# A change to a kernel

A Trainium2 kernel in raw Bass. Each change is traced through the code before it is run; then its result is given, and at the end why.

## The inputs

From the reference program:

~~~python
D_MODEL = 1024
BATCH = 1
SEQ = 256
DEPTH = 2
M_HEADS = 4
M_HEAD_DIM = 256
M_WIDTH = M_HEADS * M_HEAD_DIM
M_CHUNK = 128
CONV_WIDTH = 5
ATT_SLOTS = 8
ATT_HEAD_DIM = 64
ATT_PATTERNS = ((128, 1), (512, 4), (2048, 16))
N_PATTERNS = 3
ATT_HEADS = ATT_SLOTS * N_PATTERNS
ATT_WIDTH = ATT_HEADS * ATT_HEAD_DIM
ATT_OUT = ATT_SLOTS * ATT_HEAD_DIM
D_FF = -(-8 * D_MODEL // (3 * 256)) * 256
DN_ALPHA = (2 * DEPTH) ** 0.25
DN_BETA = (8 * DEPTH) ** -0.25
LN_EPS = 1e-5
NEG = -1e30
IN_SECTIONS = (2 * M_WIDTH, M_WIDTH, M_WIDTH, 4 * M_HEADS, 3 * ATT_WIDTH, 2 * D_MODEL)
N_IN = sum(IN_SECTIONS)
CTX_LEN = 256
GRID_W = 64
N_MIXERS = 4
MLP_HIDDEN = 4 * D_MODEL
N_MOD = 6
NORM_EPS = 1e-6
NEG_INF = -1e30
ATTN_HEADS = 16
ATTN_KV_HEADS = 4
ATTN_GROUP = ATTN_HEADS // ATTN_KV_HEADS
HEAD_DIM = D_MODEL // ATTN_HEADS
WINDOW = 128
ATTN_BLOCK = 128
ROPE_BASE = 10000.0
ROPE_AXIS_DIM = HEAD_DIM // 2
ROPE_FREQS = ROPE_AXIS_DIM // 2
GLA_HEADS = 4
GLA_VAL_DIM = D_MODEL
def setup_inputs(seed=0):
    out = dict(first_inputs(seed))
    for name, value in second_inputs(seed + 1).items():
        if name != "x":
            out[name + "_2"] = value
    return out
def setup_inputs(seed=0):
    import zlib
    import numpy as np
    out = dict(_drawn_inputs(seed))
    spreads = {}
    factors = {'conv_w': 5.326,
     'conv_b': 58.199,
     'gn_w': 8.0,
     'b_ada': 5.21,
     'g_pre_mix_2': 4.575,
     'g_post_mix_2': 6.206,
     'g_pre_mlp_2': 6.005,
     'g_post_mlp_2': 6.824,
     'attn_sink_2': 8.0,
     'gla_gate_bias_2': 3.632,
     'gla_g_norm_2': 40.021}
    for name, (base, spread) in spreads.items():
        noise = np.random.default_rng([zlib.crc32(name.encode()), seed]).standard_normal(out[name].shape)
        drawn = base * np.exp(spread * noise) if base else spread * noise
        out[name] = jnp.asarray(drawn.astype(out[name].dtype))
    for name, factor in factors.items():
        out[name] = (out[name] * factor).astype(out[name].dtype)
    return out
~~~

## The kernel

This version passes the check below. Parts that the changes do not touch are left out, as marked.

~~~python
import concourse.bass as bass
import concourse.mybir as mybir
import numpy as np
from contextlib import ExitStack
F32 = mybir.dt.float32
ALU = mybir.AluOpType
ACT = mybir.ActivationFunctionType
AX = mybir.AxisListType
P = 128
D = 1024
KD = D // P
T = 256
NT = T // P
DEPTH = 2
# ... lines 15 to 20 left out
M_WIDTH = M_HEADS * M_DIM
TAPS = 5
SLOTS, A_DIM, PATTERNS = 8, 64, ((128, 1), (512, 4), (2048, 16))
NPAT = len(PATTERNS)
A_WIDTH = NPAT * SLOTS * A_DIM
A_OUT = SLOTS * A_DIM
# ... lines 27 to 31 left out
COL_A = COL_GATE + 4 * M_HEADS
COL_GB = COL_A + 3 * A_WIDTH
RES = 2
SLOPES = np.exp2(-8.0 * np.arange(1, NPAT * SLOTS + 1, dtype=np.float32) / (NPAT * SLOTS)).astype(np.float32).reshape(NPAT, SLOTS)
RING = 7
ORDER = (1, 2, 4, 5, 7, 6, 3)
# ... lines 38 to 40 left out
KH = KD // 2
# ... lines 42 to 47 left out
WIDE = KH * PW
HEADS_PER_ADA = 4
ADA_TAIL = list(range(20, 24))
ADA_NEXT = list(range(8))
# ... lines 52 to 57 stand in the diff
    out += [("w_in", 0, KD, PW * i, PW) for i in range(4)]
    out += [("w_in", 0, KD, COL_A + PW * i, PW) for i in range(6)]
    out += [("w_in", 0, KD, COL_A + 2 * A_WIDTH + PW * i, PW) for i in range(3)]
    for i in range(2):
        out += [("w_in", 0, KD, COL_GB + PW * i, PW), ("w_in", 0, KD, COL_GB + D + PW * i, PW),
                ("w_a", 0, KD, PW * i, PW), ("w_b", 0, A_OUT // P, PW * i, PW)]
# ... lines 64 to 71 left out
HEADS, KV, HD = 16, 4, 64
# ... lines 73 to 85 left out
def half_panels():
    return [(l, w, k0 + h, half_of(k), c0, cols) for l, w, k0, k, c0, cols in PANELS for h in range(0, k, half_of(k))]
# ... lines 88 to 112 left out
def first_constants():
# ... lines 114 to 124 left out
    for tt in range(NT):
        rows = tc[tt * P:tt * P + P]
# ... lines 127 to 136 left out
    at, out = 0, {}
# ... lines 138 to 143 left out
M, ARENA = memory([("RING", RING * KH * PW), ("ADAW", ADA_SLOTS * 2 * CK), ("CROW", 3 * CK),
                   ("SMALL", SMALL2), ("CST", max(NCST, 2 * P + 3 * KH * T)),
                   ("ADAC", 6 * KD), ("ADACX", 6 * KD), ("COLS", 3 * KD), ("GROW", 2 * D),
                   ("H", NT * D), ("PAR", NPAR),
                   ("STAT", 32), ("GATE", 288), ("UT", KD * T), ("QK", 16 * T), ("SIG", KD * T), ("AQ", 12 * T),
                   ("AK", 12 * T), ("VM", NT * M_WIDTH), ("VA", NT * A_WIDTH), ("WORK", 12 * T)])
# ... lines 150 to 154 left out
STAGES = [*(f"layer {l}" for l in range(DEPTH)), "attn", "gla"]
# ... lines 156 to 161 left out
class Progress:
# ... lines 163 to 165 left out
    def step(self, name=None):
        self.count += 1
        if name is not None:
            self.marks[Progress.phase, self.engine, name] = self.count
        return 1
    def drained(self, key):
        if key is None:
            return self.step()
        self.marks[Progress.phase, "drainer", key] = self.engine
        return self.step(key + " drained")
    def at(self, name):
        return self.marks.get((Progress.phase, self.engine, name), 1)
# ... lines 178 to 183 left out
    def of(self, phase, name):
        return self.marks.get((phase, self.engine, name), 1)
def program(nc, a, out, marks):
    with ExitStack() as ctx:
        def sem(name):
            return ctx.enter_context(nc.semaphore(name))
        arena = ctx.enter_context(nc.sbuf_tensor("arena", [P, ARENA], F32))
        banks = [ctx.enter_context(nc.psum_tensor(f"bank{i}", [P, 512], F32)) for i in range(8)]
        pe_of, act_of, dve_of = ({s: sem(f"{e}_done {s}") for s in STAGES} for e in ("pe", "act", "dve"))
        rows1_in, rows2_in = sem("rows1_in"), sem("rows2_in")
        panel_in = [sem(f"panel{i}_in") for i in range(RING)]
        panels_free = sem("panels_free")
        ada_in = [sem(f"ada{i}_in") for i in range(ADA_SLOTS)]
        start_in = [sem(f"start{ft}_in") for ft in range(KD)]
        ada_free = sem("ada_free")
        cst_in, out_done = sem("cst_in"), sem("out_done")
# ... lines 200 to 205 stand in the diff
        small_in, par2_in = sem("small_in"), sem("par2_in")
        row_out, row_in = sem("row_out"), sem("row_in")
        decay_out, decay_in = sem("decay_out"), sem("decay_in")
        gate_rows = nc.dram_tensor("gate_rows", (len(GATE_ROWS), D), F32).ap()
        decay_rows = nc.dram_tensor("decay_rows", (DEPTH, 4 * PW), F32).ap()
        PE, AC, DV = (Progress(n, marks) for n in ("pe", "act", "dve"))
        def area(start, *shape):
            n = int(np.prod(shape))
            v = arena[:, start:start + n]
            if len(shape) == 1:
                return v
            names = "abcd"[:len(shape)]
            return v.rearrange(f"p ({' '.join(names)}) -> p {' '.join(names)}", **dict(zip(names, shape)))
        ring = area(M["RING"], RING, KH, PW)
# ... lines 220 to 242 left out
        UT = area(M["UT"], KD, T)
        QK = area(M["QK"], 16, T)
        SIG = area(M["SIG"], KD, T)
# ... lines 246 to 248 left out
        VM = area(M["VM"], NT, M_WIDTH)
        rows = area(M["VM"], 2, D)
# ... lines 251 to 253 left out
        OAT = area(M["QK"] + 3072, A_OUT // P, T)
# ... lines 255 to 266 left out
        W = M["WORK"]
# ... lines 268 to 273 left out
        sg = area(W, 4, 2 * T)
# ... lines 275 to 346 left out
        def slot(n, k, cols):
            if cols == WIDE:
                return ring[:, n % RING, :, :].rearrange("p a b -> p (a b)").unsqueeze(1)
            return ring[:, n % RING, :k, :cols]
        def half_source(job, q):
            return a["w_ada"][job, q * HP:q * HP + HP, :].rearrange("(c p) k -> p c k", p=P)
        def settled(engine, stage):
            engine.wait_ge(pe_of[stage], PE.of(stage, "end"))
            engine.wait_ge(act_of[stage], AC.of(stage, "end"))
            engine.wait_ge(dve_of[stage], DV.of(stage, "end"))
        def combos(stage, nh):
            return [area(M["CST"] + 2 * P + KH * nh * i, KH, nh) for i in range(3)]
        wsum = area(M["CROW"], KH, 2 * P)
# ... lines 360 to 365 stand in the diff
        down_k = [half_of(min(KD, FFT - KD * kg)) for kg in range(3)]
        down_sum = area(M["SIG"], KH, 2 * P)
        down_at = {5: M["SIG"] + 1024, 6: M["SIG"] + 1536, 4: M["VA"] + 2048, 7: M["VA"] + 2560}
        down_out = area(M2["UT2"], KD, 2 * T)
        up_x = [UT[:, KH * j:KH * j + KH, P * n:P * n + P] for j in range(2) for n in range(2)]
        up_sums = {i: area(M["QK"] + KH * P * j, KH, P) for j, i in enumerate((5, 6, 7, 4))}
        UP = [(name, p) for p in range(5) for name in ("W1", "W3")]
        spare_sum = area(M["SIG"] + 1024, KH, 2 * P)
# ... lines 374 to 379 left out
        def up_out(name, p):
            if name == "W3":
                return GT[:, 4 * p:4 * p + 4, :]
            return sg[:, 2 * (p % 2):2 * (p % 2) + 2, :].rearrange("p a (b c) -> p (a b) c", b=2)
# ... lines 384 to 408 left out
        def tile(key):
            return banks[marks.get((Progress.phase, "bank", key), 0)]
        block = ctx.enter_context(nc.Block())
        @block.tensor
        def _(pe):
            st = {"next": 0, "tenant": {}, "held": set(), "panel": 0, "free": 0}
            def open_tile(key, b=None):
                if b is None:
                    b = st["next"]
                    while b in st["held"]:
                        b = (b + 1) % 8
                    st["next"] = (b + 1) % 8
                if b in st["tenant"]:
                    drained(*st["tenant"][b])
                st["tenant"][b] = key, Progress.phase
                marks[Progress.phase, "bank", key] = b
                return banks[b]
            def mm(out, lhsT, rhs, start=True, stop=True, done=None, t=False):
                if t:
                    ins = nc.tensor.transpose(out, lhsT, rhs)
                else:
                    ins = nc.tensor.matmul(out, lhsT, rhs, start=start, stop=stop)
                if done:
                    ins.then_inc(pe_done, PE.step(done + " full"))
                elif st["free"]:
                    ins.then_inc(panels_free, st["free"])
                    st["free"] = 0
            def panel(k=KD):
                w = []
                for h in range(0, k, half_of(k)):
                    n = st["panel"]
                    st["panel"] += 1
                    pe.wait_ge(panel_in[n % RING], 16 * (n // RING + 1))
                    w += [ring[:, n % RING, i, :] for i in range(half_of(k))]
                return w
# ... lines 444 to 448 left out
            def release(w):
                st["free"] += -(-len(w) // KH)
            def drained(key, stage=None):
                stage = stage or Progress.phase
                who = marks.get((stage, "drainer", key))
                if who == "act":
                    pe.wait_ge(act_of[stage], AC.of(stage, key + " drained"))
                if who == "dve":
                    pe.wait_ge(dve_of[stage], DV.of(stage, key + " drained"))
            def feature_tiles(key, w, n, x, k=KD, cols=0, by_half=None):
                ps = open_tile(key)
                for j in range(2):
                    for i in range(k):
                        if by_half and j == 0 and i % 4 == 0:
                            tag, tts, stage = by_half
                            for tt in tts:
                                drained(f"{tag} {tt} {i // 4}", stage)
                        mm(ps[:, j * T:j * T + T], w[i][:, cols + (2 * n + j) * P:cols + (2 * n + j + 1) * P], x[:, i, :],
                           start=(i == 0), stop=(i == k - 1), done=key if j == 1 and i == k - 1 else None)
# ... lines 468 to 530 left out
            for l in range(DEPTH):
# ... lines 532 to 621 left out
                def scores(u):
# ... lines 623 to 625 left out
                    for tt in range(NT):
                        keys = [f"SC {2 * u + e} {tt}" for e in range(2)]
                        tiles = [open_tile(k) for k in keys]
                        for g, (c0, c1, k0) in enumerate(((0, T, 0), (T, T + P, tt * P), (T + P, T + 2 * P, tt * P))):
                            for e in range(2):
                                rows = slice(A_DIM * e, A_DIM * e + A_DIM)
# ... lines 632 to 643 left out
                def values(u):
# ... lines 645 to 653 left out
                    for j, (g, tt, c0, cols) in enumerate(steps):
                        for e in range(2):
                            n = 2 * u + e
                            x = PT[e][:, tt, :] if g == 0 else PT[e][:, 1 + g, tt * P:tt * P + P]
# ... lines 658 to 663 stand in the diff
                va(1, w)
                release(w)
                w = panel()
                va(2, w)
# ... lines 668 to 670 left out
                release(w)
                w = panel()
                va(4, w)
                va(5, w)
                release(w)
                turned(1)
# ... lines 677 to 696 stand in the diff
                        if name == "WB":
# ... lines 698 to 704 stand in the diff
                        release(w)
                wo = [panel(), panel()]
                for tt in range(NT):
                    for p in range(2):
                        key = f"WO {p} {tt}"
                        ps = open_tile(key)
                        for k in range(KD):
# ... lines 712 to 714 left out
                            if k % 2 == 0:
                                pe.wait_ge(dve_done, DV.at(f"mix {k // 2}"))
                            mm(ps[:, :PW], MIX[:, k, tt * P:tt * P + P], wo[p][k][:, :PW], start=(k == 0), stop=(k == KD - 1),
                               done=key if k == KD - 1 else None)
                        if tt == NT - 1:
                            release(wo[p])
                tile_transposes("U", 0, (1,))
                def up(name, p, order):
                    q = quarters(first_of[l, "w1"] + 2 * UP.index((name, p)))
                    ops = {1: (q[0], up_x[0]), 2: (q[1], up_x[2]), 4: (q[3], up_sums[4]), 5: (up_sum(UP.index((name, p))), up_sums[5]),
                           7: (q[2], up_sums[7]), 6: (q[0], up_sums[6]), 3: (q[1], up_x[3])}
                    for i in order:
# ... lines 727 to 759 left out
                for p in range(2):
                    tiles = {}
                    for kg, kh in enumerate(down_k):
# ... lines 763 to 774 left out
                        ops = {1: (q[0], x[0]), 2: (q[1], x[2]), 4: (q[3], sums[4]), 5: (down_sum[:, :kh], sums[5]),
# ... lines 776 to 778 left out
                        for i in ORDER:
                            key, at = down_bank(p, i)
                            if key not in tiles:
                                tiles[key] = open_tile(key)
                                st["held"].add(marks[Progress.phase, "bank", key])
                                opened = True
                            else:
                                opened = False
# ... lines 787 to 859 left out
            def fast_mlp(tag, l, nh, seam, seam_over):
# ... lines 861 to 863 left out
                def up(p, i):
                    ops = operands(quarters(first_of[l, "w_mlp_in"] + 2 * p), x, *tcomb)
# ... lines 866 to 872 left out
                before = 2 if nh == P else 1
# ... lines 874 to 888 left out
                for p in range(2):
                    tiles = {}
                    for kg in range(MT // KD):
# ... lines 892 to 895 left out
                        ops = operands(q, x, late_tokens, *tcomb[1:], late_sum) if apart else operands(q, x, *tcomb)
# ... lines 897 to 980 left out
            def scores(t):
                pe.wait_ge(dve_done, DV.at(f"rope {t}"))
                for tt in range(2):
                    keys = [f"SL {t} {e} {tt}" for e in range(2)]
                    tiles = [open_tile(k) for k in keys]
                    for e in range(2):
                        rows = slice(HD * e, HD * e + HD)
# ... lines 988 to 990 left out
                for tt in range(2):
                    for e in range(2):
                        rows = slice(HD * e, HD * e + HD)
# ... lines 994 to 1093 left out
            def gv(p, i):
                a11, a12, a21, a22 = quarters(gv_panel(p))
# ... lines 1096 to 1241 left out
        def _(act):
            def func(out, x, f, **kw):
                return nc.scalar.activation(out, x, f, **kw)
            def drain(key, out, f=ACT.Copy):
                return nc.scalar.activation(out, tile(key)[:, :out.free_size()], f)
# ... lines 1247 to 1317 left out
            for l in range(DEPTH):
# ... lines 1319 to 1333 left out
                else:
                    act.wait_ge(dve_of[f"layer {l - 1}"], DV.of(f"layer {l - 1}", "cols T"))
                    tile_modulated("T", 0, (0,))
                    act.wait_ge(dve_of[f"layer {l - 1}"], DV.of(f"layer {l - 1}", "ln2 moments 1"))
                    func(rstd[:, 1:2], mv[:, 1, 1:2], ACT.Sqrt, bias=LN_EPS).then_inc(act_done, AC.step("last root"))
                    tile_modulated("T", 0, (1,))
                    act.wait_ge(dve_of[f"layer {l - 1}"], DV.of(f"layer {l - 1}", "ln2 1"))
                    tile_modulated("T", 1, (0,))
                for nj in range(8):
                    if nj < 4:
                        act.wait_ge(pe_done, PE.at(f"O {nj} full"))
                        drain(f"O {nj}", SIG[:, 2 * nj:2 * nj + 2, :].rearrange("p a b -> p (a b)"), ACT.Sigmoid).then_inc(
                            act_done, AC.drained(f"O {nj}"))
                    else:
# ... lines 1348 to 1350 left out
                        act.wait_ge(pe_done, PE.at(f"VM {n} full"))
                        drain(f"VM {n}", VM[:, n % 2, PW * (n // 2):PW * (n // 2) + PW]).then_inc(
                            act_done, AC.drained(f"VM {n}"))
                if l == 0:
                    act.wait_ge(c_in[1], 16)
                    for i in (1, 2):
                        func(csig[i], crow[:, i, :D], ACT.Sigmoid).then_inc(act_done, AC.step(f"sigmoid {i}"))
                act.wait_ge(dve_done, DV.at("gates abs"))
# ... lines 1359 to 1362 left out
                for n in range(8):
# ... lines 1364 to 1371 left out
                    if n == 4:
                        row_to_all(stage, "g1", 0)
                        act.wait_ge(decay_out, 16 * (l + 1))
                        act.dma_start(DR.rearrange("p h s -> p (h s)"), decay_rows[l].partition_broadcast(P)).then_inc(decay_in, 16)
                for n in range(12):
# ... lines 1377 to 1381 left out
                    if n in (6, 7):
                        drain(f"AQK {n}", x[:, 2 * m:2 * m + 2, :].rearrange("p a b -> p (a b)")).then_inc(
                            act_done, AC.drained(f"AQK {n}"))
                    else:
                        for e in range(2):
                            func(in_classes(x[:, 2 * m + e, :]), by_residue(ps[:, e * T:e * T + T]), ACT.Copy).then_inc(
# ... lines 1388 to 1390 left out
                def va(n):
                    act.wait_ge(pe_done, PE.at(f"VA {n} full"))
                    drain(f"VA {n}", VA[:, n % 2, PW * (n // 2):PW * (n // 2) + PW]).then_inc(
# ... lines 1394 to 1401 left out
                def turned(u):
                    for n in (2 * u, 2 * u + 1):
                        if u:
                            act.wait_ge(pe_done, PE.at(f"AV {u - 1} full"))
                        for b in range(2):
                            act.wait_ge(pe_done, PE.at(f"PT {n} {b} full"))
                            drain(f"PT {n} {b}", PT[n % 2][:, 2 * b:2 * b + 2, :].rearrange("p a b -> p (a b)")).then_inc(
                                act_done, AC.drained(f"PT {n} {b}"))
                def values(u):
                    act.wait_ge(pe_done, PE.at(f"AV {u} full"))
# ... lines 1412 to 1422 stand in the diff
                va(2)
                turned(0)
                exponentials_of(1)
# ... lines 1426 to 1450 stand in the diff
                root_of("ln1", 1)
                def first_up(name, p):
                    if name == "W1" and p >= 2:
                        act.wait_ge(dve_done, DV.at(f"up {p - 2}"))
                    act.wait_ge(pe_done, PE.at(f"{name} {p} 1 full"))
                    func(up_blocks(name, p)[1, 2], tile(f"{name} {p} 1")[:, :2 * P].rearrange("p (a b) -> p a b", a=2),
                        ACT.Copy).then_inc(act_done, AC.drained(f"{name} {p} 1"))
# ... lines 1458 to 1460 left out
                for p in range(5):
# ... lines 1462 to 1470 left out
                    if p == 0:
                        act.dma_start(ctx_early, a["ctx"].rearrange("(t p) n -> p t n", p=P)).then_inc(params_in, 16)
                        if l == DEPTH - 1:
# ... lines 1474 to 1482 left out
                drain("W1 10", sg[:, 2, :], ACT.Silu).then_inc(act_done, AC.drained("W1 10"))
                def first_product(p):
                    act.wait_ge(pe_done, PE.at(f"W2 {p} {2 - p} 2 full"))
                    func(down_block(p, 1, 2), tile(f"W2 {p} A")[:, :2 * P].rearrange("p (a b) -> p a b", a=2),
                        ACT.Copy).then_inc(act_done, AC.step(f"W2 {p} copied"))
                if l == DEPTH - 1:
                    act.wait_ge(dve_done, DV.at("W3 10 drained"))
                    act.wait_ge(params_in, 16 + 32 * DEPTH)
# ... lines 1491 to 1598 left out
            def fast_mlp(tag, nh, extra, post_row):
                hid = area(G0, MT, 2 * nh)
                before = 2 if nh == P else 1
# ... lines 1602 to 1811 left out
            tile_roots("mix", "gla", 2, "Y", lambda tt: modulated2("Y", tt, 3))
# ... lines 1813 to 1824 left out
        def _(dve):
# ... lines 1826 to 1945 left out
            def panel_sums(name, n, i, after, wsum=wsum):
                a11, a12, a21, a22 = quarters(n)
                made = POOL_PANELS.get((Progress.phase, name))
                if made is not None and i == 5:
                    return
                if made is not None and i == 6:
                    dve.wait_ge(mlp_sums_made, 2 * made + 2)
                if i == 5:
                    for m in (n, n + 1):
                        dve.wait_ge(panel_in[m % RING], 16 * (m // RING + 1))
                    if after:
                        dve.wait_ge(pe_done, PE.at(f"{after} full"))
                    tt_(wsum, a21, a22, ALU.add).then_inc(dve_done, DV.step(f"{name} w5"))
                    dve.wait_ge(dve_done, DV.count)
                    tt_(a21, a11, a21, ALU.subtract).then_inc(dve_done, DV.step(f"{name} w7"))
                elif i == 6:
                    dve.wait_ge(pe_done, PE.at(f"{after} full"))
                    tt_(a11, wsum, a11, ALU.subtract).then_inc(dve_done, DV.step(f"{name} w6"))
                else:
                    dve.wait_ge(pe_done, PE.at(f"{after} full"))
                    dve.wait_ge(dve_done, DV.count)
                    tt_(a12, a12, a11, ALU.subtract).then_inc(dve_done, DV.step(f"{name} w3"))
            def token_sums(name, x, tcomb, again, T7=None):
                (b11, b12, b21, b22), (T1, T2, T4) = x, tcomb
                dve.wait_ge(dve_done, DV.count)
                if again:
                    tt_(T2, b12, b11, ALU.add).then_inc(dve_done, DV.step(f"{name} x6"))
                    marks[Progress.phase, "dve", f"{name} x7"] = DV.count
                    dve.wait_ge(dve_done, DV.count)
                    tt_(T1, b22, T2, ALU.subtract).then_inc(dve_done, DV.step(f"{name} x5"))
                else:
                    tt_(T1, b12, b11, ALU.subtract).then_inc(dve_done, DV.step(f"{name} x5"))
                    dve.wait_ge(dve_done, DV.count)
                    tt_(T2, b22, T1, ALU.subtract).then_inc(dve_done, DV.step(f"{name} x6"))
                    tt_(b12 if T7 is None else T7, b22, b12, ALU.subtract).then_inc(dve_done, DV.step(f"{name} x7"))
                dve.wait_ge(dve_done, DV.count)
                tt_(T4, T2, b21, ALU.subtract).then_inc(dve_done, DV.step(f"{name} x4"))
            def first_sum(name, c, read):
                dve.wait_ge(act_done, AC.at(f"{name} 1 drained"))
                dve.wait_ge(pe_done, PE.at(f"{name} 2 full"))
                tt_(c[1, 1], c[1, 2], read(2), ALU.add).then_inc(dve_done, DV.drained(f"{name} 2"))
                marks[Progress.phase, "dve", f"{name} c11"] = DV.count
            def product_sums(name, c, read):
                dve.wait_ge(pe_done, PE.at(f"{name} 6 full"))
                dve.wait_ge(dve_done, DV.count)
                tt_(c[1, 2], c[1, 2], read(6), ALU.add).then_inc(dve_done, DV.drained(f"{name} 6"))
                dve.wait_ge(dve_done, DV.count)
                dve.wait_ge(pe_done, PE.at(f"{name} 7 full"))
                tt_(c[2, 2], c[1, 2], read(7), ALU.add).then_inc(dve_done, DV.drained(f"{name} 7"))
                dve.wait_ge(dve_done, DV.count)
                dve.wait_ge(pe_done, PE.at(f"{name} 4 full"))
                tt_(c[2, 1], c[2, 2], read(4), ALU.subtract).then_inc(dve_done, DV.drained(f"{name} 4"))
                marks[Progress.phase, "dve", f"{name} c21"] = DV.count
                yield
                dve.wait_ge(pe_done, PE.at(f"{name} 5 full"))
                tt_(c[1, 2], c[1, 2], read(5), ALU.add).then_inc(dve_done, DV.step())
                tt_(c[2, 2], c[2, 2], read(5), ALU.add).then_inc(dve_done, DV.drained(f"{name} 5"))
                marks[Progress.phase, "dve", f"{name} c22"] = DV.count
                yield
                dve.wait_ge(pe_done, PE.at(f"{name} 3 full"))
                dve.wait_ge(dve_done, DV.count)
                tt_(c[1, 2], c[1, 2], read(3), ALU.add).then_inc(dve_done, DV.drained(f"{name} 3"))
                marks[Progress.phase, "dve", f"{name} c12"] = DV.count
# ... lines 2009 to 2016 left out
            def up_panel(at):
# ... lines 2018 to 2020 left out
                read = up_read(at)
# ... lines 2022 to 2039 left out
            def down_sums(p, kg, i):
                n = first_of[l, "w2"] + 2 * (3 * p + kg)
                name = f"W2 {p} {kg}"
                a11, a12, a21, a22 = quarters(n, down_k[kg])
# ... lines 2044 to 2084 left out
            def down_products(p):
                def read(i):
# ... lines 2087 to 2230 left out
            for l in range(DEPTH):
# ... lines 2232 to 2274 left out
                stt(gw[:, 0, :], z, -1.0, z, ALU.mult, ALU.max).then_inc(dve_done, DV.step("gates abs"))
                dve.wait_ge(act_done, AC.at("softplus"))
                stt(gw[:, 3, :], z, 0.0, gw[:, 2, :], ALU.min, ALU.subtract).then_inc(dve_done, DV.step("lf"))
                for n in range(8):
# ... lines 2279 to 2297 left out
                    if n == 1:
                        dve.wait_ge(pe_done, PE.at("CS full"))
                        ps = tile("CS")
                        for d in range(2):
                            cs = ps[:, d * 32:d * 32 + 32].rearrange("p (t g) -> p t g", t=NT)[:, :, 8 * d + 4:8 * d + 8]
                            tt_(aB[:, 0, d, :, :], gz[:, :, 8 * d:8 * d + 4], cs, ALU.subtract).then_inc(dve_done, DV.step())
# ... lines 2304 to 2315 left out
                beside = iter([(q, [("ada", 0)]) for q in ADA_TAIL] +
                              [(q, [("next", 0)] if l + 1 < DEPTH else [("next", 1), ("nextx", 2)]) for q in ADA_NEXT] +
                              [(q, [("ada", 1), ("adax", 2)]) for q in ADA_LATER[:4]])
                def beside_mix(n):
                    for _ in range(n):
                        q, conds = next(beside)
                        ada_turn(q, conds)
                        if q == ADA_TAIL[-1]:
                            gate("g2")
                for n in range(12):
                    for h, s in minis(n):
# ... lines 2327 to 2332 stand in the diff
                            dve.wait_ge(pe_done, PE.at(f"PT {n - 2} 1 full"))
                        x = SC[n % 2]
                        for tt in range(NT):
                            dve.wait_ge(pe_done, PE.at(f"SC {n} {tt} full"))
# ... lines 2337 to 2344 left out
                    for n in (2 * u, 2 * u + 1):
                        dve.wait_ge(act_done, AC.at(f"slot exp {n}"))
                        V.reciprocal(att[:, n % 2, 3, :], att[:, n % 2, 2, :]).then_inc(dve_done, DV.step())
                        dve.wait_ge(dve_done, DV.count)
# ... lines 2349 to 2377 stand in the diff
                    for half in range(2):
                        residual(f"WO {half} {tt}", tt, half, 0)
                    normalise_tile("ln1", tt)
                up_weight_sum(0, 6)
# ... lines 2382 to 2384 left out
                token_sums("U", up_x, [up_sums[i] for i in (5, 6, 4)], False, up_sums[7])
                first_sum("W1 0", up_blocks("W1", 0), up_read(0))
                first_sum("W3 0", up_blocks("W3", 0), up_read(1))
                up_weight_sum(1, 6)
                up_weight_sum(1, 3)
                for at in range(len(UP)):
# ... lines 2391 to 2395 left out
                    if l == DEPTH - 1 and at in UP_TURNS:
                        beside_mix(1)
# ... lines 2398 to 2404 left out
                tt_(GT[:, 20:22, :].rearrange("p a b -> p (a b)"), tile("W3 10")[:, :], sg[:, 2, :], ALU.mult).then_inc(
# ... lines 2406 to 2444 left out
            def post(tag, at, tiles_, rows_used, rows_sem, n, after=None, evict=None, z=None, by_tile=False):
                gp, _, tmp, _ = norm_places(at)
# ... lines 2447 to 2492 left out
            def fast_mlp(tag, l, nh, between, post):
# ... lines 2494 to 2499 left out
                before = 2 if nh == P else 1
# ... lines 2501 to 2504 left out
                for p, (name, n) in enumerate(jobs):
                    c, read = blocks(p), reader(name)
# ... lines 2507 to 2521 left out
                for at, (p, kg) in enumerate(steps):
# ... lines 2523 to 2525 left out
                    before = done(*steps[at - 1], 6) if at else f"{jobs[-1][0]} 6"
# ... lines 2527 to 2544 left out
                    if (p, kg) == (1, 2 if nh == T else 3):
                        tiles_, rows_used, sem_, count, _ = post
# ... lines 2547 to 2555 left out
                    if kg == MT // KD - 1:
# ... lines 2557 to 2559 left out
                        read = lambda i, key=key: tile(f"{key} {i}")[:, :2 * nh].rearrange("p (a b) -> p a b", b=2 * P)
                        first_sum(key, c, read)
                tiles_, rows_used, _, _, after = post
# ... lines 2563 to 2841 left out
        def _(sp):
            for tt in range(NT):
                sp.dma_start(H[:, tt, :], a["x"][tt * P:tt * P + P, :]).then_inc(x_in[tt], 16)
            sp.dma_start(crow[:, 0, :], a["conds"][0].partition_broadcast(P)).then_inc(c_in[0], 16)
            sp.dma_start(cst[:, :4 * P], a["consts"][:, :4 * P]).then_inc(cst_in, 16)
            for n, (l, w, k0, k, c0, cols) in enumerate(half_panels()):
# ... lines 2848 to 2853 left out
                sp.dma_start(slot(n, k, cols), src).then_inc(panel_in[n % RING], 16)
# ... lines 2855 to 2857 left out
            for tt in range(NT):
                sp.wait_ge(dve_of["gla"], DV.of("gla", f"mlp out x {tt}"))
# ... lines 2860 to 2862 left out
        def _(pool):
            pool.wait_ge(first_free, 1)
            pool.dma_start(crow[:, 1:3, :].rearrange("p a k -> p (a k)"),
                           a["conds"][1:3].rearrange("a k -> (a k)").partition_broadcast(P)).then_inc(c_in[1], 16)
            jobs = [(l if q in ADA_LATER else l + 1, q) for l in range(DEPTH + 1) for q in ADA_LATER + ADA_NEXT]
            def weight_sums(l, at):
                n = first_of[l, "w1"] + 2 * at
                a11, a12, a21, a22 = quarters(n)
                for m in (n, n + 1):
                    pool.wait_ge(panel_in[m % RING], 16 * (m // RING + 1))
                if sum_before(at) is not None:
                    name, p = UP[sum_before(at)]
                    pool.wait_ge(pe_of[f"layer {l}"], PE.of(f"layer {l}", f"{name} {p} 5 full"))
                    pool.wait_ge(dve_of[f"layer {l}"], DV.of(f"layer {l}", f"{name} {p} w6"))
                else:
                    pool.wait_ge(dve_of[f"layer {l}"], DV.of(f"layer {l}", "y_m"))
                    pool.wait_ge(pe_of[f"layer {l}"], PE.of(f"layer {l}", "WA 3 full"))
# ... lines 2880 to 2885 stand in the diff
                    n = first_of[1, "w_mlp_in"] + 4 + 2 * at
                    a11, a12, a21, a22 = quarters(n)
                    for m in (n, n + 1):
                        pool.wait_ge(panel_in[m % RING], 16 * (m // RING + 1))
                    fifth = "mlp out 0 5" if before == "mlp out 0 3" else f"{before} 5"
                    pool.wait_ge(pe_of["gla"], PE.of("gla", f"{fifth} full"))
                    pool.wait_ge(dve_of["gla"], DV.of("gla", f"{before} w6"))
                    nc.gpsimd.tensor_tensor(wsum, a21, a22, ALU.add).then_inc(mlp_sums_made, 1)
                    pool.wait_ge(mlp_sums_made, 2 * at + 1)
                    nc.gpsimd.tensor_tensor(a21, a11, a21, ALU.subtract).then_inc(mlp_sums_made, 1)
            def value_sums(p):
                a11, a12, a21, a22 = quarters(gv_panel(p))
                for m in range(gv_panel(p), gv_panel(p) + 2):
                    pool.wait_ge(panel_in[m % RING], 16 * (m // RING + 1))
                if p:
                    pool.wait_ge(pe_of["gla"], PE.of("gla", "GV 0 5 full"))
                    pool.wait_ge(dve_of["gla"], DV.of("gla", "GV 0 w6"))
                else:
                    pool.wait_ge(pe_of["attn"], PE.of("attn", "end"))
                    pool.wait_ge(dve_of["attn"], DV.of("attn", "end"))
                nc.gpsimd.tensor_tensor(wsum, a21, a22, ALU.add).then_inc(gv_sums_made, 1)
                pool.wait_ge(gv_sums_made, 2 * p + 1)
                nc.gpsimd.tensor_tensor(a21, a11, a21, ALU.subtract).then_inc(gv_sums_made, 1)
# ... lines 2909 to 2914 stand in the diff
                if FIRST_UP_JOB <= n < FIRST_UP_JOB + 3:
                    for at in ((0, 1, 2, 3, 4), (5, 6, 7), (8, 9))[n - FIRST_UP_JOB]:
                        weight_sums(1, at)
                pool.wait_ge(ada_free, n + 1)
                pool.dma_start(adaw[:, n % ADA_SLOTS], half_source(job, q)).then_inc(ada_in[n % ADA_SLOTS], 16)
            mlp_sums()
def host_layout(inputs):
# ... lines 2922 to 2925 left out
    w_in = f["w_in"]
    one, zero = np.ones(D, np.float32), np.zeros(D, np.float32)
    params, prev = [], [(one, zero)]
    for l in range(DEPTH):
        prev.append((f["ln2_g"][l], f["ln2_b"][l]))
    for l in range(DEPTH):
        params.append(np.concatenate([
# ... lines 2933 to 2935 left out
            np.moveaxis(w_in[l][:, COL_GATE:COL_A].reshape(KD, P, 16), 0, 1).reshape(P, -1),
# ... lines 2937 to 2977 left out
    for _ in range(2):
# ... lines 2979 to 2984 left out
~~~

## The check

Each version is built for the chip and then run in the instruction-level simulator with its race detector on. The run must end, and the outputs must be finite and agree with the reference within bounds. A version can fail by a data race, a semaphore race, a deadlock, NaN or inf, wrong values, a read of memory that it has not written, or a refusal by the build. The simulator fills memory that was never written with NaN and refuses most reads of bytes that still belong to an earlier tile.

## Change 1, to the kernel above

~~~diff
--- before.py
+++ after.py
@@ -52,6 +52,8 @@
 UP_TURNS = (3, 6)
 MINI_TURNS = (2, 4, 6, 8, 9, 11)
 FIRST_UP_JOB = 52
+GATE_JOBS = {14: [(0, 0, 0), (0, 0, 1)], 15: [(0, 1, 0)], 16: [(0, 1, 1)],
+             45: [(1, 0, 0)], 46: [(1, 0, 1)], 47: [(1, 1, 0)], 48: [(1, 1, 1)]}
 UP_AFFINE = (2, 5, 8)
 def layer_panels():
     out = [("w_in", k, 1, COL_V, WIDE) for k in range(KD)]
@@ -200,6 +202,7 @@
         x_in = [sem(f"x{tt}_in") for tt in range(NT)]
         c_in = [sem(f"c{i}_in") for i in range(2)]
         up_sums_made, gv_sums_made = sem("up_sums_made"), sem("gv_sums_made")
+        gate_sums_made = sem("gate_sums_made")
         mlp_sums_made = sem("mlp_sums_made")
         masks_in, first_free = sem("masks_in"), sem("first_free")
         params_in, prev_in, ranks_in = sem("params_in"), sem("prev_in"), sem("ranks_in")
@@ -360,6 +363,18 @@
         late_sum, late_tokens = area(M2["UT2"], KH, 2 * P), area(M2["UT2"] + KH * 2 * P, KH, T)
         first_of = {(l, w): min(n for n, j in enumerate(half_panels()) if j[:2] == (l, w))
                     for l in range(2) for w in ("w_mlp_in", "w_mlp_out", "w1", "w2", "w_gla") if l == 0 or w != "w_gla"}
+        gate_first = {l: min(n for n, j in enumerate(half_panels()) if j[:2] == (l, "w_in") and j[4] == COL_GB) for l in range(DEPTH)}
+        def gate_panel_at(l, p, b):
+            return gate_first[l] + 7 * p + 2 * b
+        gate_sum = area(M["GROW"] + D, KH, 2 * P)
+        gate_tokens = {i: area(M["VM"] + KH * P * j, KH, P) for j, i in enumerate((5, 6, 7, 4))}
+        def gates_made(l, p, b, i):
+            return 2 * (4 * l + 2 * p + b) + (1 if i == 5 else 2)
+        def gate_key(p, b):
+            return f"{('GA', 'GB')[b]} p{p}"
+        def gate_blocks(b):
+            x = [sg[:, 2 * i + b, :].rearrange("p (a t) -> p a t", a=2) for i in range(2)]
+            return {(i, m): x[i - 1][:, :, P * (m - 1):P * m] for i in (1, 2) for m in (1, 2)}
         def quarters(n, kh=KH):
             a, b = ring[:, n % RING, :kh], ring[:, (n + 1) % RING, :kh]
             return a[:, :, :2 * P], b[:, :, :2 * P], a[:, :, 2 * P:], b[:, :, 2 * P:]
@@ -658,6 +673,23 @@
                             mm(ps[A_DIM * e:A_DIM * e + A_DIM, c0:c0 + cols],
                                VA[:, tt, g * A_OUT + n * A_DIM:g * A_OUT + (n + 1) * A_DIM], x, start=(j == 0),
                                stop=(j == len(steps) - 1), done=key if e and j == len(steps) - 1 else None)
+                def gate_products(p, b, order):
+                    key = gate_key(p, b)
+                    q = quarters(gate_panel_at(l, p, b))
+                    ops = {1: (q[0], up_x[0]), 2: (q[1], up_x[2]), 4: (q[3], gate_tokens[4]), 5: (gate_sum, gate_tokens[5]),
+                           7: (q[2], gate_tokens[7]), 6: (q[0], gate_tokens[6]), 3: (q[1], up_x[3])}
+                    for i in order:
+                        ps = open_tile(f"{key} {i}")
+                        if i in (4, 5, 6, 7):
+                            pe.wait_ge(dve_done, DV.at(f"gates x{i}"))
+                        if i in (6, 3):
+                            pe.wait_ge(dve_done, DV.at(f"{key} w{i}"))
+                        if i in (5, 7):
+                            pe.wait_ge(gate_sums_made, gates_made(l, p, b, i))
+                        for e in range(2):
+                            for k in range(KH):
+                                mm(ps[:, e * P:e * P + P], ops[i][0][:, k, e * P:e * P + P], ops[i][1][:, k, :], start=(k == 0),
+                                   stop=(k == KH - 1), done=f"{key} {i}" if e and k == KH - 1 else None)
                 w = panel()
                 va(0, w)
                 scores(0)
@@ -677,20 +709,24 @@
                 values(0)
                 scores(2)
                 w = panel()
-                feature_tiles("GA 0", w, 0, UT)
+                gate_products(0, 0, ORDER[:4])
                 values(1)
-                feature_tiles("GA 1", w, 1, UT)
+                gate_products(0, 0, ORDER[4:])
                 release(w)
                 turned(2)
                 scores(3)
                 w = panel()
-                feature_tiles("GB 0", w, 0, UT)
+                gate_products(0, 1, ORDER[:4])
                 values(2)
-                feature_tiles("GB 1", w, 1, UT)
+                gate_products(0, 1, ORDER[4:])
                 release(w)
                 turned(3)
                 for p in range(2):
-                    for name in ("GA", "GB", "WA", "WB")[2 * (p == 0):]:
+                    for b in range(2 * p):
+                        w = panel()
+                        gate_products(p, b, ORDER)
+                        release(w)
+                    for name in ("WA", "WB"):
                         w = panel(A_OUT // P if name == "WB" else KD)
                         if name == "WA":
                             pe.wait_ge(dve_done, DV.at("y_m"))
@@ -698,7 +734,7 @@
                             for u in range(SLOTS // 2):
                                 pe.wait_ge(act_done, AC.at(f"AV {u} drained"))
                         for n in range(2):
-                            x, k = {"WA": (SIG, KD), "WB": (OAT, A_OUT // P)}.get(name, (UT, KD))
+                            x, k = {"WA": (SIG, KD), "WB": (OAT, A_OUT // P)}[name]
                             feature_tiles(f"{name} {2 * p + n}", w, n, x, k)
                             if (p, name, n) == (0, "WA", 0):
                                 values(3)
@@ -1412,11 +1448,19 @@
                     ps = tile(f"AV {u}")
                     func(by_residue(OAT[:, u, :]), in_classes(ps[:, :T]), ACT.Copy).then_inc(
                         act_done, AC.drained(f"AV {u}"))
-                def opened(b, n):
-                    name = ("GA", "GB")[b]
-                    act.wait_ge(pe_done, PE.at(f"{name} {n} full"))
-                    drain(f"{name} {n}", sg[:, 2 * (n % 2) + b, :], ACT.Sigmoid).then_inc(
-                        act_done, AC.drained(f"{name} {n}"))
+                def first_gate(p, b):
+                    key = gate_key(p, b)
+                    if p:
+                        act.wait_ge(dve_done, DV.at("mix 0"))
+                    act.wait_ge(pe_done, PE.at(f"{key} 1 full"))
+                    func(gate_blocks(b)[1, 2], tile(f"{key} 1")[:, :2 * P].rearrange("p (a b) -> p a b", a=2), ACT.Copy).then_inc(
+                        act_done, AC.drained(f"{key} 1"))
+                def opened(p, b):
+                    for n in range(2):
+                        for m in (1, 2):
+                            act.wait_ge(dve_done, DV.at(f"{gate_key(p, b)} c{n + 1}{m}"))
+                        x = sg[:, 2 * n + b, :]
+                        func(x, x, ACT.Sigmoid).then_inc(act_done, AC.step(f"{('GA', 'GB')[b]} {2 * p + n} open"))
                 va(0)
                 exponentials_of(0)
                 va(1)
@@ -1426,25 +1470,25 @@
                 va(3)
                 va(4)
                 va(5)
-                act.dma_start(rows[:, :, :].rearrange("p a b -> p (a b)"),
-                              a["ln_mid"][l].partition_broadcast(P)).then_inc(rows2_in, 16)
                 values(0)
                 turned(1)
                 exponentials_of(2)
-                opened(0, 0)
+                first_gate(0, 0)
                 values(1)
-                opened(0, 1)
                 turned(2)
                 exponentials_of(3)
-                opened(1, 0)
+                opened(0, 0)
+                first_gate(0, 1)
                 values(2)
-                opened(1, 1)
                 turned(3)
+                opened(0, 1)
                 values(3)
                 for b in range(2):
-                    for n in range(2, 4):
-                        act.wait_ge(dve_done, DV.at(f"mix {n - 2}"))
-                        opened(b, n)
+                    first_gate(1, b)
+                for b in range(2):
+                    opened(1, b)
+                act.dma_start(rows[:, :, :].rearrange("p a b -> p (a b)"),
+                              a["ln_mid"][l].partition_broadcast(P)).then_inc(rows2_in, 16)
                 root_of("ln1", 0)
                 act.wait_ge(dve_done, DV.at("cols U"))
                 tile_modulated("U", 0, (0, 1))
@@ -2327,6 +2371,17 @@
                         dve_mini(h, s)
                     if l == DEPTH - 1 and n in MINI_TURNS:
                         beside_mix(1)
+                def gate_panel(p, b):
+                    key, n = gate_key(p, b), gate_panel_at(l, p, b)
+                    c = gate_blocks(b)
+                    read = lambda i: tile(f"{key} {i}")[:, :2 * P].rearrange("p (a b) -> p a b", a=2)
+                    dve.wait_ge(gate_sums_made, gates_made(l, p, b, 7))
+                    panel_sums(key, n, 6, f"{key} 1", gate_sum)
+                    panel_sums(key, n, 3, f"{key} 2")
+                    first_sum(key, c, read)
+                    for _ in product_sums(key, c, read):
+                        pass
+                token_sums("gates", up_x, [gate_tokens[i] for i in (5, 6, 4)], False, gate_tokens[7])
                 for u in range(SLOTS // 2):
                     for n in (2 * u, 2 * u + 1):
                         if u:
@@ -2349,29 +2404,34 @@
                         for tt in range(NT):
                             ts(SC[n % 2][:, tt, :], SC[n % 2][:, tt, :], att[:, n % 2, 3, tt:tt + 1], None, ALU.mult).then_inc(
                                 dve_done, DV.step(f"probs {n}" if tt else None))
+                    if u >= 2:
+                        gate_panel(0, u - 2)
                     if l == DEPTH - 1:
                         beside_mix(1)
                 for p in range(2):
+                    for b in range(2 * p):
+                        gate_panel(p, b)
+                        beside_mix((2, 0)[l])
                     for n in range(2):
                         j = 2 * p + n
                         dve.wait_ge(pe_done, PE.at(f"WA {j} full"))
                         ps = tile(f"WA {j}")
-                        dve.wait_ge(act_done, AC.at(f"GA {j} drained"))
+                        dve.wait_ge(act_done, AC.at(f"GA {j} open"))
                         dve.wait_ge(pe_done, PE.at("AV 3 full"))
                         tt_(MIX[:, 2 * j:2 * j + 2, :].rearrange("p a b -> p (a b)"), ps[:, :], sg[:, 2 * n, :], ALU.mult).then_inc(
                             dve_done, DV.drained(f"WA {j}"))
-                        beside_mix(((1, 1, 1, 0), (1, 1, 0, 0))[l][j])
+                        beside_mix(((1, 1, 1, 1), (1, 1, 0, 0))[l][j])
                     for n in range(2):
                         j = 2 * p + n
                         dve.wait_ge(pe_done, PE.at(f"WB {j} full"))
                         ps = tile(f"WB {j}")
-                        dve.wait_ge(act_done, AC.at(f"GB {j} drained"))
+                        dve.wait_ge(act_done, AC.at(f"GB {j} open"))
                         x = MIX[:, 2 * j:2 * j + 2, :].rearrange("p a b -> p (a b)")
                         tt_(sg[:, 2 * n + 1, :], ps[:, :], sg[:, 2 * n + 1, :], ALU.mult).then_inc(
                             dve_done, DV.drained(f"WB {j}"))
                         dve.wait_ge(dve_done, DV.count)
                         tt_(x, x, sg[:, 2 * n + 1, :], ALU.add).then_inc(dve_done, DV.step(f"mix {j}"))
-                        beside_mix(((1, 5, 0, 3), (1, 0, 0, 1))[l][j])
+                        beside_mix(((0, 0, 1, 3), (1, 0, 0, 1))[l][j])
                 columns("U", 3)
                 dve.wait_ge(row_in, rows_by(stage, "g1"))
                 for tt in range(NT):
@@ -2880,6 +2940,20 @@
                 nc.gpsimd.tensor_tensor(up_sum(at), a21, a22, ALU.add).then_inc(up_sums_made, 1)
                 pool.wait_ge(up_sums_made, made(l, at, 5))
                 nc.gpsimd.tensor_tensor(a21, a11, a21, ALU.subtract).then_inc(up_sums_made, 1)
+            def gate_weight_sums(l, p, b):
+                n = gate_panel_at(l, p, b)
+                a11, a12, a21, a22 = quarters(n)
+                for m in (n, n + 1):
+                    pool.wait_ge(panel_in[m % RING], 16 * (m // RING + 1))
+                if p or b:
+                    before = gate_key(p, 0) if b else gate_key(0, 1)
+                    pool.wait_ge(pe_of[f"layer {l}"], PE.of(f"layer {l}", f"{before} 5 full"))
+                    pool.wait_ge(dve_of[f"layer {l}"], DV.of(f"layer {l}", f"{before} w6"))
+                else:
+                    pool.wait_ge(pe_of[f"layer {l}"], PE.of(f"layer {l}", "S 3 full"))
+                nc.gpsimd.tensor_tensor(gate_sum, a21, a22, ALU.add).then_inc(gate_sums_made, 1)
+                pool.wait_ge(gate_sums_made, gates_made(l, p, b, 5))
+                nc.gpsimd.tensor_tensor(a21, a11, a21, ALU.subtract).then_inc(gate_sums_made, 1)
             def mlp_sums():
                 names = [f"mlp in {p}" for p in range(1, MLP // PW)] + [f"mlp out {p} {kg}" for p in range(2) for kg in range(4)]
                 for at, (before, name) in enumerate(zip(names, names[1:])):
@@ -2909,6 +2983,8 @@
             for n, (job, q) in enumerate(jobs + [(DEPTH + 1, q) for q in ADA_LATER]):
                 if n in (74, 78):
                     value_sums((n - 74) // 4)
+                for job_ in GATE_JOBS.get(n, ()):
+                    gate_weight_sums(*job_)
                 if n == 26:
                     for at in range(len(UP)):
                         weight_sums(0, at)
~~~

### Trace

1. Inventory, in the diff's order.
- `GATE_JOBS`: ties eight gate sums (l, p, b) to trips 14, 15, 16 and 45 to 48 of the pool loop.
- New semaphore `gate_sums_made`.
- New views: `gate_sum` on GROW+D, `gate_tokens` on VM, `gate_blocks` on `sg`; helpers for panel numbers and counts.
- PE: `gate_products`, seven products per gate panel, replaces `feature_tiles` for GA and GB; one tile per product.
- ACT: `first_gate` and a new `opened`; the `ln_mid` DMA into `rows` (VM) moves after the last `opened`.
- DVE: `gate_panel`, `token_sums("gates", ...)`, waits renamed to `open`, changed `beside_mix` counts.
- Pool: `gate_weight_sums`, called at the top of a trip, before that trip's ada DMA.

2. Sizes. `gate_sum` is KH x 2P = 4 x 256 = 1024 floats, the second half of GROW (2 x D = 2048). `gate_tokens` is four areas of 512 floats = 2048, exactly VM (NT x M_WIDTH = 2 x 1024). Both fit, and the arena does not grow. Pool operands are ring and GROW, all SBUF, so the PSUM ban on GpSimd is respected. `product_sums` reads one PSUM tile per instruction, the other operand being `sg`.

3. Can `rows` and `gate_tokens` clash in VM? The DMA now follows `opened(1, 1)`, which waits for `GB p1 c12`; that DVE step waits for `GB p1 3 full`. Product 3 is the last of `ORDER` on the PE, and the Trainium skill says that matmuls complete in program order. So every token-sum read is over before the DMA. Closed for the GA and GB reads.

4. PE banks in `gate_products(0, 0)`: products 1, 2, 4, 5, then AV 1, then 7, 6, 3 make eight tiles, which is all eight banks. The tenants before them are the `SC 4` and `SC 5` tiles and older ones, drained by the softmax of u=2, which DVE runs before `gate_panel(0, 0)`. Product 1 is drained by ACT's `first_gate`. `turned(2)` then reopens banks whose drains lie in `gate_panel(0, 0)`, whose seven inputs are already issued. No cycle.

5. `sg` reuse for p=1: `first_gate` writes `sg[:, b]` after `mix 0`, the last read of `sg[:, 0]` and `sg[:, 1]`. `sg[:, 2+b]` is written by DVE after its own `mix 1`, behind `dve.wait_ge(dve_done, DV.count)` in `product_sums`. Closed.

6. `gate_sums_made`: each pair adds 2, only the pool increments it, and the order l, p, b matches `2 * (4 * l + 2 * p + b)`. The last pair, (1,1,1), gives 15 and 16. Closed.

7. Does the total of `beside_mix` still fit its iterator? Layer 0 before: WA 3 + WB (1+5+0+3) = 12. After: two panels of 2 = 4, WA 4, WB (0+0+1+3) = 4, so 12 = 4 tail + 8 next. Layer 1: MINI_TURNS 6, u loop 4, WA 2, WB 2, UP_TURNS 2 = 16 = 4 + 8 + 4. The totals hold.

8. Which pool trips load those jobs? `jobs` holds `ADA_LATER + ADA_NEXT` per layer. The definition of `ADA_LATER` is left out; `ADA_NEXT` is 0..7 and `ADA_TAIL` is 20..23, so the rest is 16 parts and a layer takes 24 jobs. The `beside` jobs are then 12..23 in layer 0 and 36..51 in layer 1. The printed constants agree: `FIRST_UP_JOB = 52` is the trip after 51, and `if n == 26` with two slots is the trip reached once job 23 is consumed (the DMA of trip 25 needs it). `ADA_SLOTS` is also left out, but two fits both.

9. Layer 0 by hand. Trip 14 is reached once DMA 13 is issued, that is, with two slots, once job 11 is consumed, before any beside turn. It makes (0,0,0), then (0,0,1) after `GA p0 w6`. DVE takes job 12 after WA 0 and job 13 after WA 1. Trip 14 then issues DMA 14; trip 15 makes (0,1,0), needing only GB p0, and issues DMA 15. `gate_panel(1, 0)` runs, then DVE takes jobs 14 and 15. Trip 16 makes (0,1,1) after `GA p1 w6`; job 16 is first wanted after `gate_panel(1, 1)`. No cycle.

10. Layer 1 by hand, in DVE order: minis take 36..41; u=0 takes 42; u=1 takes 43; u=2 runs `gate_panel(0, 0)` and takes 44; u=3 runs `gate_panel(0, 1)` and takes 45; WA 0 takes 46, WA 1 takes 47, WB 0 takes 48 from `(1, 0, 0, 1)`; then p=1 runs `gate_panel(1, 0)`.
- Trip 45 makes (1,0,0), needing `S 3 full`, then loads 45: fine.
- Trip 46 makes (1,0,1) after `GA p0 w6`, then loads 46, wanted at WA 0: fine.
- Trip 47 makes (1,1,0) after `GB p0 w6`, then loads 47, wanted at WA 1: fine.
- Trip 48 makes (1,1,1) first. Its `before` is `gate_key(1, 0)`, GA p1, so it waits for `GA p1 5 full` and `GA p1 w6`.

11. Is job 48 wanted before `GA p1 w6`? DVE issues that step in `gate_panel(1, 0)`, behind the whole p=0 body, including the `beside_mix(1)` of WB 0. That turn processes job 48, whose data comes only from `pool.dma_start(adaw[:, n % ADA_SLOTS], ...)` at the end of trip 48. The pool sits ahead of that DMA, in `pool.wait_ge(dve_of[f"layer {l}"], DV.of(f"layer {l}", f"{before} w6"))`. So DVE waits for DMA 48, the pool waits for a later DVE step, and neither can move. The body of `ada_turn` is left out, but it must wait for `ada_in` before reading that slot.

12. Can the off-by-one escape? With jobs one lower, WB 0 would take 47, whose trip needs only GB p0, and no cycle would form. Against that, layer 1's UP turns check the numbering: trip 53, sums 5 to 7, is open once job 50 is consumed at `at` 3, and trip 54 once job 51 is consumed at `at` 6. Both fit 36..51 ending just before 52. More slots do not help, since the block is in program order in the pool's own queue, not in `ada_free`.

13. Other possible faults: `gate_sum` overlaps the second row of GROW, probably g2. Its load on ACT is in left-out lines; anything after `opened(1, 1)` is behind the last PE reads. No race is shown.

14. Weighing: the operands, banks, sizes and counts of layer 0 hold. The cycle of steps 10 and 11 in layer 1 does not depend on timing: trip 48 holds back the ada load that DVE needs before it can reach `GA p1 w6`. It is met on every schedule if the job numbering is as derived. The forecast is a deadlock in layer 1; what remains uncertain is the left-out `ADA_LATER` and `ada_turn`.

Verdict before the run: it deadlocks (chance of passing: 13 in 100).

### Result

The version deadlocked.

~~~text
DeadlockException: Deadlock detected!
simulate(): machine quiescent with 40 timeline(s) still parked — deadlock:
  core 0 I-12319: parked on SemWait { wait: SyncWait { sync_type: semaphore, id: 122, ant_name: Some("ada0_in"), wait_mode: sem_ge_imm, wait_value: Some(400), wait_reg: None }, receive_overhead_ns: 11 }
  core 0 I-15532: parked on SemWait { wait: SyncWait { sync_type: semaphore, id: 121, ant_name: Some("panels_free"), wait_mode: sem_ge_imm, wait_value: Some(137), wait_reg: None }, receive_overhead_ns: 0 }
  core 0 I-16017: parked on SemWait { wait: SyncWait { sync_type: semaphore, id: 109, ant_name: Some("dve_done layer 1"), wait_mode: sem_ge_imm, wait_value: Some(361), wait_reg: None }, receive_overhead_ns: 35 }
  core 0 I-3612: parked on SemWait { wait: SyncWait { sync_type: semaphore, id: 109, ant_name: Some("dve_done layer 1"), wait_mode: sem_ge_imm, wait_value: Some(361), wait_reg: None }, receive_overhead_ns: 29 }
[cut]
~~~

## Trying a fix

Steps 10 and 11 found it: `ada0_in` at 400 is slot 0's 25th load, with two slots job 48; `dve_done layer 1` at 361 is likely `GA p1 w6`. The message is cut. The repair can let load 48 precede sum (1, 1, 1); trip 49 does, since job 49 waits until WB 3.

~~~diff
--- before.py
+++ after.py
@@ -54,5 +54,5 @@
 FIRST_UP_JOB = 52
 GATE_JOBS = {14: [(0, 0, 0), (0, 0, 1)], 15: [(0, 1, 0)], 16: [(0, 1, 1)],
-             45: [(1, 0, 0)], 46: [(1, 0, 1)], 47: [(1, 1, 0)], 48: [(1, 1, 1)]}
+             45: [(1, 0, 0)], 46: [(1, 0, 1)], 47: [(1, 1, 0)], 49: [(1, 1, 1)]}
 UP_AFFINE = (2, 5, 8)
 def layer_panels():
~~~

Load 48 needs only job 46 consumed, so WB 0 gets it and DVE reaches `GA p1 w6`. Trip 49 then makes the sum before `gate_panel(1, 1)`, and load 49 follows in time for WB 3. The order of the sums and `gates_made` are unchanged, and no other trip waits on a later DVE step. The risk is a race or wrong values in layer 1 beyond the old stop; layer 0 has already run the same code. Chance of passing: 83 in 100.

The patched version passed the check.

The pass confirms that moving one entry to trip 49 cures the deadlock in the simulator; the patched version was not run on a chip. All eight gate sums stay on the pool. Load 49 now queues behind the last pair. Moving WB 0's `beside_mix` turn behind `gate_panel(1, 0)` is another place, untested. The trip numbers rest on the left-out `ADA_LATER` and `ADA_SLOTS`.

## Why change 1 failed

The rule is in the code: the pool runs its waits and DMA issues in program order, so a wait at the top of a trip holds back that trip's load and every later one. None of these loads may be one that the awaited engine needs before it reaches the awaited step.

Before the change these trips held only the `ada_free` wait and the load. A chip would hang too; the Trainium skill's page on debugging hangs lists unsatisfiable waits as a cause.

The trace in hindsight. Steps 10 and 11 decided it, and both hold. Step 4 is too wide in one clause: of the older tenants, the `AV 0` and `PT` tiles are drained by ACT, in `values` and `turned`, and not by the softmax of u=2; its conclusion stands. Steps 8, 11 and 12 rested on left-out lines, the values of `ADA_LATER` and `ADA_SLOTS` and the body of `ada_turn`; the parked wait for 400 on `ada0_in` bears them out, and so does the repair, which moves only the pair (1, 1, 1). Step 13 guessed that the second row of GROW is g2; the patched version keeps that `gate_sum` placement and shows no race there.

To carry over. When work that waits on a consumer engine is put ahead of a load in one in-order queue, list which load the consumer needs before it reaches the awaited step, and check that the load is issued ahead of the wait in that queue, here in an earlier trip.
